# A change to a kernel

A Trainium2 kernel in Tile for eight cores. Each change is traced through the code before it is run; then its result is given, and at the end why.

## The inputs

From the reference program:

~~~python
D_MODEL = 1024
BATCH = 1
SEQ = 2048
DEPTH = 1
CHUNK = 64
D_MIX = 2 * D_MODEL
D_MLSTM = D_MIX // 2
D_CONV = D_MIX - D_MLSTM
N_HEADS = 4
HEAD_DIM = D_MLSTM // N_HEADS
CONV_WIDTH = 31
D_IN_PROJ = 5 * D_MLSTM + 2 * N_HEADS + 3 * D_CONV
EPS = 1e-6
M_INIT = -1e30
kernel_name = "hybrid_mlstm_conformer_conv_block"
_first_inputs = setup_float32
_narrow_inputs = setup_float32
_drawn_inputs = setup_float32
def setup_float32(seed: int = 0) -> dict:
    key = jax.random.key(0)
    ks = jax.random.split(key, 12)
    f32 = jnp.float32
    x = jax.random.normal(ks[0], (BATCH, SEQ, D_MODEL), f32)
    norm_g = 1.0 + 0.02 * jax.random.normal(ks[1], (DEPTH, D_MODEL), f32)
    w_in = jax.random.normal(ks[2], (DEPTH, D_MODEL, D_IN_PROJ), f32) * D_MODEL ** -0.5
    i_bias = 0.1 * jax.random.normal(ks[3], (DEPTH, N_HEADS), f32)
    f_bias = (jnp.linspace(3.0, 6.0, N_HEADS, dtype=f32)[None, :]
              + 0.1 * jax.random.normal(ks[4], (DEPTH, N_HEADS), f32))
    b_gates = jnp.concatenate([i_bias, f_bias], axis=-1)
    mh_norm_g = 1.0 + 0.02 * jax.random.normal(ks[5], (DEPTH, D_MLSTM), f32)
    conv_w = jax.random.normal(ks[6], (DEPTH, CONV_WIDTH, D_CONV), f32) * CONV_WIDTH ** -0.5
    conv_b = 0.02 * jax.random.normal(ks[7], (DEPTH, D_CONV), f32)
    conv_ln_g = 1.0 + 0.02 * jax.random.normal(ks[8], (DEPTH, D_CONV), f32)
    conv_ln_b = 0.02 * jax.random.normal(ks[9], (DEPTH, D_CONV), f32)
    w_out = jax.random.normal(ks[10], (DEPTH, D_MIX, D_MODEL), f32) * D_MIX ** -0.5
    final_norm_g = 1.0 + 0.02 * jax.random.normal(ks[11], (D_MODEL,), f32)
    return {"x": x, "norm_g": norm_g, "w_in": w_in, "b_gates": b_gates,
            "mh_norm_g": mh_norm_g, "conv_w": conv_w, "conv_b": conv_b,
            "conv_ln_g": conv_ln_g, "conv_ln_b": conv_ln_b, "w_out": w_out,
            "final_norm_g": final_norm_g}
def setup_float32(seed=0):
    import zlib
    import numpy as np
    out = dict(_first_inputs(seed))
    spreads = {}
    factors = {'norm_g': 2.764,
     'mh_norm_g': 7.209,
     'conv_b': 6.48,
     'conv_ln_g': 8.0,
     'conv_ln_b': 8.0,
     'final_norm_g': 2.828}
    for name, (base, spread) in spreads.items():
        noise = np.random.default_rng([zlib.crc32(name.encode()), seed]).standard_normal(out[name].shape)
        drawn = base * np.exp(spread * noise) if base else spread * noise
        out[name] = __import__('jax').numpy.asarray(drawn.astype(out[name].dtype))
    for name, factor in factors.items():
        out[name] = (out[name] * factor).astype(out[name].dtype)
    return out
def setup_float32(seed=0):
    out = dict(_narrow_inputs(seed))
    wider = {'mh_norm_g': 3.92, 'conv_ln_g': 5.44, 'conv_ln_b': 5.17, 'final_norm_g': 3.18}
    for name, times in wider.items():
        mean = out[name].mean()
        out[name] = (mean + times * (out[name] - mean)).astype(out[name].dtype)
    return out
def setup_float32(seed=0):
    import zlib
    import numpy as np
    out = dict(_drawn_inputs(seed))
    spreads = {}
    factors = {}
    for name, (base, spread) in spreads.items():
        noise = np.random.default_rng([zlib.crc32(name.encode()), seed]).standard_normal(out[name].shape)
        drawn = base * np.exp(spread * noise) if base else spread * noise
        out[name] = __import__('jax').numpy.asarray(drawn.astype(out[name].dtype))
    for name, factor in factors.items():
        out[name] = (out[name] * factor).astype(out[name].dtype)
    return out
def setup_inputs():
    return {k: jnp.asarray(v).astype(jnp.bfloat16) for k, v in setup_float32(0).items()}
~~~

## The kernel

This version passes the check below.

~~~python
import numpy as np
import ml_dtypes
import concourse.bass as bass
import concourse.tile as tile
from concourse import mybir
from concourse.libnrt import PhysicalAddress, get_dma_mask_from_physical, logical_to_physical_core_id
F32 = mybir.dt.float32
BF = mybir.dt.bfloat16
ACT = mybir.ActivationFunctionType
ALU = mybir.AluOpType
AX = mybir.AxisListType
GROUPS = [list(range(8))]
EPS = 1e-6
HC = ("core_a", "core_b")
def input_shard_spec():
    return {
        "conv_w": (None, None, HC),
        "conv_b": (None, HC),
        "conv_ln_g": (None, HC),
        "conv_ln_b": (None, HC),
        "mh_norm_g": (None, HC),
    }
def _const_tables():
    s = np.arange(128)
    idn = np.eye(128, dtype=np.float32)
    tri = (s[:, None] <= s[None, :]).astype(np.float32)
    neg = np.where(s[:, None] <= s[None, :], 0.0, -1e30).astype(np.float32)
    anti = np.zeros((128, 32), np.float32)
    for l in range(31):
        anti[30 - l, l] = 1.0
    mk = np.zeros((128, 16), np.float32)
    mk[s, s // 8] = 0.5
    f = np.concatenate([idn, tri, neg], 1)
    b = np.concatenate([idn, anti, mk], 1).astype(ml_dtypes.bfloat16)
    return f, b
def kernel(tc, ins, outs):
    nc = tc.nc
    pid = nc.partition_id()
    head = pid // 2
    half = pid % 2
    out = outs[0]
    x = ins["x"][0]
    win = ins["w_in"][0].rearrange("(k p) n -> p k n", p=128)
    wout_d = ins["w_out"][0].rearrange("(k p) n -> p k n", p=128)
    from contextlib import ExitStack
    with ExitStack() as es:
        P = es.enter_context(tc.tile_pool(name="main", bufs=1))
        XP = es.enter_context(tc.tile_pool(name="xp", bufs=2))
        WK = es.enter_context(tc.tile_pool(name="wk", bufs=2))
        SM = es.enter_context(tc.tile_pool(name="sm", bufs=1))
        PS = es.enter_context(tc.tile_pool(name="ps", bufs=8, space=bass.MemoryType.PSUM))
        DR = es.enter_context(tc.tile_pool(name="dr", bufs=1, space=bass.MemoryType.DRAM))
        def ps(shape, dt=F32):
            t = PS.tile([128, 512] if dt == F32 else [128, 1024], dt, tag="ps", name="ps")
            if len(shape) == 2:
                return t[:shape[0], :shape[1]]
            n = shape[1] * shape[2]
            return t[:shape[0], :n].rearrange("p (a b) -> p a b", b=shape[2])
        es.enter_context(tc.manual_schedule(engines={mybir.EngineType.PE, mybir.EngineType.DVE, mybir.EngineType.Activation, mybir.EngineType.Pool}))
        tf, tb = _const_tables()
        t_f = nc.inline_tensor(tf, name="ctabf")
        t_b = nc.inline_tensor(tb, name="ctabb")
        t_half = nc.inline_tensor(np.array([[0.0] * 128, [1.0] * 128], np.float32), name="chalf")
        def allgather(o, i, pat):
            with tc.collective(replica_groups=GROUPS, shared_outs=[o], sems=1) as cc:
                inc = cc.remote_dma_broadcast_einops(o, i, remote_sem=cc.sems[0], repeat=pat)
                cc.wait_inc(cc.sems[0], inc, acquire=[o])
        def alltoall(o, pairs, pat="R p S t -> S p R t"):
            with tc.collective(replica_groups=GROUPS, shared_outs=[o], sems=1) as cc:
                inc = 0
                for oo, ii in pairs:
                    inc += cc.remote_dma_broadcast_einops(oo, ii, remote_sem=cc.sems[0], rearrange=pat)
                cc.wait_inc(cc.sems[0], inc, acquire=[o])
        def rsqrt(o, i, n, p=128):
            nc.gpsimd.tensor_tensor(out=o, in0=i, in1=mhalf[:p, :n], op=ALU.pow)
        warm = P.tile([128, 512], BF, name="warm", tag="t_ct")
        nc.vector.memset(warm[:], 0.0)
        def warmup(n):
            pz = ps([128, 512])
            for i in range(n):
                nc.tensor.matmul(pz, warm[:, 0:128], warm[:], start=i == 0, stop=i == n - 1)
        warmup(6)
        onesf = P.tile([128, 128], F32, name="onesf")
        nc.vector.memset(onesf[:], 1.0)
        mhalf = SM.tile([128, 16], F32, name="mhalf")
        nc.vector.memset(mhalf[:], -0.5)
        va = P.tile([128, 8, 257], BF, name="va")
        nc.vector.memset(va[:, :, 256:257], 1.0)
        Z = SM.tile([128, 2, 48], BF, name="Z")
        nc.vector.memset(Z[:], 0.0)
        Pex = SM.tile([128, 9], F32, name="Pex")
        nc.vector.memset(Pex[:, 0:1], 0.0)
        gb = P.tile([128, 1024], BF, name="gb", tag="t_gb")
        nc.scalar.dma_start(gb[:], ins["norm_g"][0:1, :].partition_broadcast(128))
        cB = P.tile([128, 176], BF, name="cB")
        nc.scalar.dma_start(cB[:], t_b[:, :])
        idb, anti, mk = cB[:, 0:128], cB[:, 128:160], cB[:, 160:176]
        cwn = SM.tile([31, 256], BF, name="cwn")
        nc.scalar.dma_start(cwn[:], ins["conv_w"][0])
        xall = P.tile([128, 8, 1024], BF, name="xall", tag="xog")
        def xload(c):
            nc.sync.dma_start(xall[:, c, :], x[bass.ds(half * 1024 + c * 128, 128), :])
        wv = P.tile([128, 8, 261], BF, name="wv", tag="t_wv")
        nc.gpsimd.dma_start(wv[:, :, 256:261], win[:, :, bass.ds(head + 5120, 5)])
        xload(0)
        xload(1)
        xload(2)
        nc.sync.dma_start(wv[:, :, 0:256], win[:, :, bass.ds(head * 256 + 2048, 256)])
        xload(3)
        for c in range(4, 8):
            xload(c)
        hf = SM.tile([128, 1], F32, name="hf")
        nc.gpsimd.dma_start(hf[:], t_half[bass.ds(half, 1), :].rearrange("o p -> p o"))
        bgn = SM.tile([128, 2], BF, name="bgn")
        bgsrc = ins["b_gates"][0:1, :]
        nc.gpsimd.dma_start(bgn[:, 0:1], bgsrc[:, bass.ds(head, 1)].partition_broadcast(128))
        nc.gpsimd.dma_start(bgn[:, 1:2], bgsrc[:, bass.ds(head + 4, 1)].partition_broadcast(128))
        def wload(i, off):
            w = P.tile([128, 8, 256], BF, name=f"w{i}", tag=f"wog{i}")
            nc.sync.dma_start(w[:, :, :], win[:, :, bass.ds(head * 256 + off, 256)])
            return w
        pw = ps([128, 2, 32], BF)
        for m in range(2):
            nc.tensor.transpose(pw[:, m, 0:31], cwn[:, m * 128:(m + 1) * 128], anti[0:31, 0:31])
        uT = P.tile([128, 8, 1024], BF, name="uT")
        rs = SM.tile([128, 9, 3], F32, name="rs")
        G = SM.tile([128, 8, 2], F32, name="G")
        xs = [(xall[:, c, :], 128, 128 * c) for c in range(8)]
        xns = {}
        SPLIT = (0,)
        def xg(i):
            xt, n, _ = xs[i]
            xns[i] = XP.tile([128, 1024], BF, name="xn", tag="xn", bufs=3)
            nc.vector.tensor_tensor(xns[i][:n, :], xt[:n, :], gb[:n, :], ALU.mult)
        def sq(i):
            xt, n, _ = xs[i]
            junk = XP.tile([128, 1024], BF, name="junk", tag="junk")
            m = 560 if i in SPLIT else 1024
            nc.scalar.activation(junk[:n, :m], xt[:n, :m], ACT.Square, scale=1.0 / 32, accum_out=rs[:n, i, 0:1])
            if m < 1024:
                nc.vector.scalar_tensor_tensor(junk[:n, m:], xt[:n, m:], 1.0 / 1024, xt[:n, m:], ALU.mult, ALU.mult, accum_out=rs[:n, i, 2:3])
        def eps(i):
            n = xs[i][1]
            if i in SPLIT:
                nc.vector.scalar_tensor_tensor(rs[:n, i, 0:1], rs[:n, i, 0:1], EPS, rs[:n, i, 2:3], ALU.add, ALU.add)
            else:
                nc.vector.tensor_scalar(rs[:n, i, 0:1], rs[:n, i, 0:1], EPS, None, ALU.add)
            rsqrt(rs[:n, i, 1:2], rs[:n, i, 0:1], 1, n)
        def xn_(i):
            n = xs[i][1]
            nc.vector.tensor_scalar(xns[i][:n, :], xns[i][:n, :], rs[:n, i, 1:2], None, ALU.mult)
        def xT(i):
            _, n, col = xs[i]
            pa, pb = ps([128, 6, n], BF), ps([128, 2, n], BF)
            for k in range(8):
                nc.tensor.transpose(pa[:, k, :] if k < 6 else pb[:, k - 6, :], xns[i][:n, k * 128:(k + 1) * 128], idb[:n, :n])
            nc.vector.tensor_copy(uT[:, 0:6, col:col + n], pa)
            nc.scalar.copy(uT[:, 6:8, col:col + n], pb)
        def vproj(c):
            pv = ps([128, 261])
            for k in range(8):
                nc.tensor.matmul(pv, uT[:, k, 128 * c:128 * c + 128], wv[:, k, :], start=k == 0, stop=k == 7)
            nc.scalar.copy(va[:, c, 0:256], pv[:, 0:256])
            nc.scalar.copy(G[:, c, :], pv[:, 256:261:4])
        warmup(7)
        nc.vector.tensor_copy(Z[:, :, 8:39], pw[:, :, 0:31])
        zdr = DR.tile([256, 48], BF, name="zdr")
        nc.sync.dma_start(zdr[:].rearrange("(m p) k -> p m k", p=128), Z[:])
        sq(0)
        eps(0)
        xg(0)
        xn_(0)
        sq(1)
        eps(1)
        xg(1)
        wpad = P.tile([128, 16, 40], BF, name="wpad", tag="t_D")
        zv = zdr[:].rearrange("(g c) k -> c g k", c=16)
        for p_ in range(8):
            nc.sync.dma_start(wpad[p_::8, :, :], zv[:, :, 8 - p_:48 - p_])
        for c in range(8):
            if c + 2 < 8:
                sq(c + 2)
                if c > 1:
                    xg(c + 2)
            if c + 1 < 8 and c:
                xn_(c + 1)
            if not c:
                xn_(1)
            xT(c)
            if c < 1:
                warmup(1)
            if c + 2 < 8:
                eps(c + 2)
            if c < 2:
                xg(c + 2)
            if c:
                vproj(c - 1)
        vproj(7)
        wg = wload(0, 6152)
        wa = wload(1, 5128)
        cF = P.tile([128, 384], F32, name="cF")
        nc.sync.dma_start(cF[:], t_f[:, :])
        idf, tri, neg = cF[:, 0:128], cF[:, 128:256], cF[:, 256:384]
        wk = wload(2, 1024)
        Wb = P.tile([128, 16, 40, 16], BF, name="Wb", tag="t_wb")
        for g in range(16):
            nc.gpsimd.tensor_tensor(
                out=Wb[:, g, :, :],
                in0=wpad[:, g, :].unsqueeze(2).to_broadcast([128, 40, 16]),
                in1=mk.unsqueeze(1).to_broadcast([128, 40, 16]), op=ALU.mult)
        def projT(w, m, n0, nn):
            p = ps([128, nn])
            for k in range(8):
                nc.tensor.matmul(p, w[:, k, m * 128:(m + 1) * 128], uT[:, k, n0:n0 + nn], start=k == 0, stop=k == 7)
            return p
        nc.vector.tensor_tensor(G[:], G[:], bgn[:].unsqueeze(1).to_broadcast([128, 8, 2]), ALU.add)
        Gi, Gf = G[:, :, 0], G[:, :, 1]
        e1 = SM.tile([128, 8], F32, name="e1")
        nc.scalar.activation(e1[:], Gf, ACT.Abs)
        nc.scalar.activation(e1[:], e1[:], ACT.Exp, scale=-1.0)
        nc.scalar.activation(e1[:], e1[:], ACT.Ln, bias=1.0)
        lf = SM.tile([128, 8], F32, name="lf")
        nc.vector.scalar_tensor_tensor(lf[:], Gf, 0.0, e1[:], ALU.min, ALU.subtract)
        nc.vector.tensor_tensor_scan(Pex[:, 1:9], onesf[:, 0:8], lf[:], 0.0, ALU.mult, ALU.add)
        ct = P.tile([128, 2, 8, 128], BF, name="ct", tag="t_ct")
        cg = P.tile([128, 16, 132], BF, name="cg", tag="t_cg")
        def glu(m, n, mid=None):
            pg = projT(wg, m, 512 * n, 512)
            th = WK.tile([128, 512], BF, name="th", tag="th", bufs=3)
            nc.scalar.activation(th[:], pg, ACT.Tanh, scale=0.5)
            if mid:
                mid()
            pa = projT(wa, m, 512 * n, 512)
            nc.vector.scalar_tensor_tensor(
                ct[:, m, :, 64 * n:64 * n + 64].rearrange("c p j -> c j p"),
                th[:].rearrange("c (j p) -> c j p", p=8), 1.0,
                pa.rearrange("c (j p) -> c j p", p=8), ALU.add, ALU.mult)
            if n:
                for g in range(8 * m, 8 * m + 8):
                    (nc.gpsimd if m and g % 2 else nc.sync).dma_start(cg[:, g, 4:132], ct[16 * (g % 8):16 * (g % 8) + 16, g // 8, :, :])
        Fs = SM.tile([128, 9], F32, name="Fs")
        ap_ = SM.tile([128, 8], F32, name="ap_")
        aT = SM.tile([8, 128], F32, name="aT")
        adr = DR.tile([8, 128], F32, name="adr")
        cdr = DR.tile([8, 128], F32, name="cdr")
        def gates_f():
            pF = ps([128, 9])
            nc.tensor.matmul(pF, onesf[:], Pex[:], start=True, stop=False)
            nc.tensor.matmul(pF[:, 0:8], tri, lf[:], start=False, stop=True)
            nc.vector.tensor_copy(Fs[:], pF)
            nc.vector.tensor_tensor(ap_[:], Gi, Fs[:, 0:8], ALU.subtract)
        def gates_a():
            pA = ps([8, 128])
            nc.tensor.transpose(pA, ap_[:], idf)
            nc.vector.tensor_copy(aT[:], pA)
        glu(0, 0)
        glu(0, 1, gates_f)
        glu(1, 0, gates_a)
        pidv = nc.vector.partition_id()
        nc.scalar.dma_start(adr[:], aT[:])
        wzc = wload(3, 7176)
        wq = wload(4, 0)
        ar = P.tile([128, 1024], F32, name="ar", tag="t_ar")
        glu(1, 1)
        nc.scalar.dma_start(ar[:], adr[:].rearrange("(o c) t -> o (c t)", o=1).partition_broadcast(128))
        wo = P.tile([128, 16, 1024], BF, name="wout")
        hs = SM.tile([128, 64], BF, name="hs")
        hr = SM.tile([128, 8, 64], BF, name="hr")
        def halo_send():
            nc.scalar.copy(hs[:].rearrange("p (g j) -> p g j", j=4), cg[:, :, 128:132])
            allgather(hr[:], hs[:], "R p f -> S p R f")
        def halo_recv():
            nc.vector.tensor_scalar(cg[:, :, 0:4], hr[:, bass.ds(pidv // 2 * 2, 1), :].rearrange("p o (g j) -> p (o g) j", j=4), hf[:], None, ALU.mult)
        hm1 = SM.tile([128, 1], F32, name="hm1")
        nc.vector.tensor_scalar(hm1[:], hf[:], -1.0, 1e30, ALU.add, ALU.mult)
        cb = SM.tile([128, 256], BF, name="cb")
        nc.sync.dma_start(cb[:], ins["conv_b"][0:1, :].partition_broadcast(128))
        woz = P.tile([128, 8, 512], BF, name="woz")
        nc.sync.dma_start(woz[:, :, 0:256], win[:, :, bass.ds(head * 256 + 3072, 256)])
        nc.sync.dma_start(woz[:, :, 256:512], win[:, :, bass.ds(head * 256 + 4096, 256)])
        prm = SM.tile([128, 3, 2], BF, name="prm")
        for i, k in enumerate(("conv_ln_g", "conv_ln_b", "mh_norm_g")):
            nc.sync.dma_start(prm[:, i, :], ins[k][0].rearrange("(k p) -> p k", p=128))
        kT = P.tile([128, 2, 1024], BF, name="kT")
        kn = P.tile([128, 8, 256], BF, name="kn", tag="t_kn")
        kw1 = P.tile([128, 8, 256], BF, name="kw1", tag="t_kw")
        cm = P.tile([128, 1024], F32, name="cm", tag="t_cm")
        mlb = SM.tile([128, 8], F32, name="mlb")
        w1 = SM.tile([128, 8], F32, name="w1")
        so = SM.tile([128, 8], F32, name="so")
        for n in range(2):
            for m in range(2):
                p = projT(wk, m, 512 * n, 512)
                if m == 0:
                    nc.scalar.activation(kT[:, m, 512 * n:512 * n + 512], p, ACT.Copy, scale=1.0 / 16)
                else:
                    nc.vector.tensor_scalar(kT[:, m, 512 * n:512 * n + 512], p, 1.0 / 16, None, ALU.mult)
                if n == m == 0:
                    halo_send()
            if n == 0:
                nc.vector.tensor_tensor_scan(cm[:], ar[:], ar[:], -1e30, ALU.max, ALU.max)
                nc.vector.tensor_copy(mlb[:], cm[:].rearrange("p (c t) -> p c t", t=128)[:, :, 127])
                nc.vector.tensor_tensor(w1[:], ap_[:], mlb[:], ALU.subtract)
                nc.vector.tensor_tensor(so[:, 1:8], mlb[:, 0:7], mlb[:, 1:8], ALU.subtract)
                nc.scalar.activation(w1[:], w1[:], ACT.Exp)
                nc.scalar.activation(so[:, 1:8], so[:, 1:8], ACT.Exp)
                halo_recv()
        def kt(c):
            pk = ps([128, 2, 128], BF)
            for d in range(2):
                nc.tensor.transpose(pk[:, d, :], kT[:, d, c * 128:(c + 1) * 128], idb)
            nc.scalar.copy(kn[:, c, :], pk)
            nc.gpsimd.tensor_scalar(kw1[:, c, :], kn[:, c, :], w1[:, c:c + 1], None, ALU.mult)
        XL = P.tile([128, 16 * 515], BF, name="XL", tag="xog")
        Cb = XL[:, 0:4112].rearrange("p (c a b) -> p c a b", c=8, a=2)
        Cr8 = XL[:, 4112:8240].rearrange("p (r f) -> p r f", r=8)
        Cf = P.tile([128, 2, 2, 257], F32, name="Cf")
        Cx = P.tile([128, 516], BF, name="Cx")
        def rec(c, hooks=(None, None)):
            for d in range(2):
                pC = ps([128, 257])
                nc.tensor.matmul(pC, kw1[:, c, d * 128:(d + 1) * 128], va[:, c, :], start=True, stop=True)
                if c:
                    nc.vector.scalar_tensor_tensor(Cf[:, c % 2, d, :], Cf[:, 1 - c % 2, d, :], so[:, c:c + 1], pC, ALU.mult, ALU.add)
                else:
                    nc.scalar.copy(Cf[:, 0, d, :], pC)
                if hooks[d]:
                    hooks[d]()
            nc.scalar.copy(Cb[:, c + 1] if c < 7 else Cx[:, 0:514].rearrange("p (a b) -> p a b", a=2), Cf[:, c % 2])
        lng2 = SM.tile([128, 2, 2], F32, name="lng2")
        nc.vector.tensor_scalar(lng2[:], prm[:, 0:2, :], 0.5, None, ALU.mult)
        lng4 = SM.tile([128, 2, 2], F32, name="lng4")
        nc.vector.tensor_scalar(lng4[:], prm[:, 0:2, :], 0.25, None, ALU.mult)
        mhg = SM.tile([128, 2], F32, name="mhg")
        nc.vector.tensor_scalar(mhg[:], prm[:, 2, :], 0.5, None, ALU.mult)
        y = P.tile([128, 8, 256], BF, name="y", tag="t_y")
        st = SM.tile([128, 8, 2], F32, name="st")
        bss = SM.tile([128, 8, 2, 6], F32, name="bss")
        def bn(i, q0, q1):
            for q in range(q0, q1):
                nc.vector.bn_stats(bss[:, q, i, :], y[:, q, 128 * i:128 * i + 128])
        for b in range(4):
            p = ps([128, 512])
            for gi in range(4):
                g = 4 * b + gi
                for s in range(5):
                    nc.tensor.matmul(
                        p[:, gi * 128:(gi + 1) * 128], cg[:, g, 4 - s:132 - s],
                        Wb[:, g, 8 * s:8 * s + 8, :].rearrange("p q c -> p (q c)"),
                        start=s == 0, stop=s == 4)
            cs = slice(64 * b, 64 * b + 64)
            nc.vector.tensor_tensor(
                y[:, :, cs].rearrange("j q (g c) -> j g q c", c=16),
                p.rearrange("j (g q c) -> j g q c", q=8, c=16),
                cb[:, cs].rearrange("j (g c) -> j g c", c=16).unsqueeze(2).to_broadcast([128, 4, 8, 16]), ALU.add)
            kt(2 * b)
            kt(2 * b + 1)
            if b == 1:
                bn(0, 0, 5)
            elif b == 2:
                bn(0, 5, 8)
            elif b == 3:
                bn(1, 0, 8)
                for q in range(8):
                    nc.vector.bn_aggr(st[:, q, :], bss[:, q].rearrange("p i f -> p (i f)"))
            if b == 2:
                rec(0)
                rec(1)
        szc = P.tile([128, 2, 1024], BF, name="szc", tag="wog0")
        yn = P.tile([128, 8, 256], BF, name="yn", tag="wog1")
        cT = P.tile([128, 2, 1024], BF, name="cT", tag="wog2")
        rct = P.tile([128, 2, 1024], BF, name="rct", tag="wog3")
        rc = rct[:].rearrange("p m (P R t) -> p m P R t", P=2, R=8)
        cTs = cT[:].rearrange("p m (P S t) -> p m P S t", P=2, S=8)
        def zcproj(m, n):
            p = projT(wzc, m, 512 * n, 512)
            th = WK.tile([128, 512], BF, name="th", tag="th", bufs=3)
            nc.scalar.activation(th[:], p, ACT.Tanh, scale=0.5)
            return lambda: nc.vector.scalar_tensor_tensor(szc[:, m, 512 * n:512 * n + 512], th[:], 1.0, p, ALU.add, ALU.mult)
        z00 = zcproj(0, 0)
        sta = SM.tile([128, 4, 2, 16], F32, name="sta")
        allgather(sta[:].rearrange("p h a f -> p (h a) f"), st[:].rearrange("p q f -> p (q f)"), "R p f -> S p R f")
        rec(2)
        rec(3)
        z00()
        sv = sta[:, :, bass.ds(pidv % 2, 1), :].rearrange("p h o (q f) -> p f q (h o)", f=2)
        mv = SM.tile([128, 4, 8], F32, name="mv")
        dm = SM.tile([128, 8, 4], F32, name="dm")
        lr = SM.tile([128, 8], F32, name="lr")
        ln = (
            lambda: nc.vector.tensor_reduce(mv[:, 0, :], sv[:, 0], AX.X, ALU.add),
            lambda: nc.vector.scalar_tensor_tensor(dm[:], sv[:, 0], 4.0, mv[:, 0, :].unsqueeze(2).to_broadcast([128, 8, 4]), ALU.mult, ALU.subtract),
            lambda: nc.vector.tensor_tensor(dm[:], dm[:], dm[:], ALU.mult),
            lambda: nc.vector.scalar_tensor_tensor(dm[:], dm[:], 1.0 / 16, sv[:, 1], ALU.mult, ALU.add),
            lambda: nc.vector.tensor_reduce(mv[:, 1, :], dm[:], AX.X, ALU.add),
            lambda: nc.vector.tensor_scalar(mv[:, 1, :], mv[:, 1, :], 0.25, EPS, ALU.mult, ALU.add),
        )
        rec(4, (ln[0], ln[1]))
        z01 = zcproj(0, 1)
        rec(5, (ln[2], ln[3]))
        rec(6, (ln[4], ln[5]))
        rec(7)
        rsqrt(lr[:, 0:4], mv[:, 1, 0:4], 4)
        rsqrt(lr[:, 4:8], mv[:, 1, 4:8], 4)
        nc.vector.tensor_tensor(Cx[:, 514:516].bitcast(F32), cm[:, 1023:1024], Fs[:, 8:9], ALU.add)
        allgather(Cr8, Cx[:], "R p f -> S p R f")
        Cr = P.tile([128, 516], BF, name="Cr")
        nc.sync.dma_start(Cr[:].unsqueeze(1), Cr8[:, bass.ds(head * 2, 1), :])
        nc.vector.tensor_scalar(mv[:, 2, :], mv[:, 0, :], 0.25, None, ALU.mult)
        z01()
        z10 = zcproj(1, 0)
        for q in range(8):
            nc.vector.tensor_scalar(yn[:, q, :], y[:, q, :], mv[:, 2, q:q + 1], lr[:, q:q + 1], ALU.subtract, ALU.mult)
        z10()
        z11 = zcproj(1, 1)
        z11()
        qT = P.tile([128, 2, 1024], BF, name="qT")
        def qproj(m, n):
            p = projT(wq, m, 512 * n, 512)
            nc.scalar.copy(qT[:, m, 512 * n:512 * n + 512], p)
        def silu_t(m):
            pq = ps([128, 8, 128], BF)
            for q in range(8):
                nc.tensor.transpose(pq[:, q, :], yn[:, q, m * 128:(m + 1) * 128], idb)
            pt = pq.rearrange("p q j -> p j q")
            tv = XP.tile([128, 1024], BF, name="tv", tag="xn", bufs=3)
            nc.vector.tensor_scalar(tv[:].rearrange("p (j q) -> p j q", q=8), pt, lng4[:, 0, m:m + 1], lng4[:, 1, m:m + 1], ALU.mult, ALU.add)
            nc.vector.tensor_tensor(tv[:], tv[:], szc[:, m, :], ALU.mult)
            th2 = XP.tile([128, 1024], BF, name="th2", tag="junk")
            nc.scalar.activation(th2[:].rearrange("p (j q) -> p j q", q=8), pt, ACT.Tanh, scale=lng2[:, 0, m:m + 1], bias=lng2[:, 1, m:m + 1])
            return tv, th2
        def silu_d(m, tv, th2):
            nc.vector.tensor_scalar(th2[:], th2[:], 1.0, None, ALU.add)
            nc.vector.tensor_tensor(cT[:, m, :], th2[:], tv[:], ALU.mult)
        qproj(0, 0)
        s0 = silu_t(0)
        Mcb = SM.tile([128, 9], F32, name="Mcb")
        nc.vector.scalar_tensor_tensor(Mcb[:, 0:1], Cr[:, 514:516].bitcast(F32), hf[:], hm1[:], ALU.mult, ALU.add)
        nc.vector.tensor_scalar(cm[:], cm[:], Mcb[:, 0:1], None, ALU.max)
        nc.sync.dma_start(cdr[:].rearrange("c t -> (c t)").unsqueeze(0), cm[0:1, :])
        cmT = SM.tile([128, 8], F32, name="cmT")
        nc.sync.dma_start(cmT[:], cdr[:].rearrange("c t -> t c"))
        nc.vector.memset(wo[:, 0:16:4, 0:1], 0.0)
        for i in (2, 3, 0, 1):
            nc.sync.dma_start(wo[:, 4 * i:4 * i + 4, :], wout_d[:, 4 * i:4 * i + 4, :])
        fgb = P.tile([128, 1024], BF, name="fgb", tag="t_gb")
        nc.sync.dma_start(fgb[:], ins["final_norm_g"].rearrange("(o d) -> o d", o=1).partition_broadcast(128))
        nc.vector.tensor_copy(Mcb[:, 1:9], cm[:].rearrange("p (c t) -> p c t", t=128)[:, :, 127])
        al = SM.tile([128, 2, 8], F32, name="al")
        nc.vector.tensor_tensor(al[:, 0, 1:8], mlb[:, 0:7], Mcb[:, 1:8], ALU.subtract)
        nc.vector.tensor_scalar(al[:, 1, 1:8], Mcb[:, 1:8], Mcb[:, 0:1], -1.0, ALU.subtract, ALU.mult)
        nc.scalar.activation(al[:, :, 1:8], al[:, :, 1:8], ACT.Exp)
        cmv = cm[:].rearrange("p (c t) -> p c t", t=128)
        nm = P.tile([128, 8, 128], F32, name="nm", tag="t_ar")
        nc.vector.scalar_tensor_tensor(nm[:], cmv, -1.0, neg.unsqueeze(1).to_broadcast([128, 8, 128]), ALU.mult, ALU.add)
        D = P.tile([128, 8, 128], BF, name="D", tag="t_D")
        rb = P.tile([128, 8, 128], BF, name="rb", tag="t_rb")
        def dexp(c):
            nc.scalar.activation(D[:, c, :], nm[:, c, :], ACT.Exp, bias=ap_[:, c:c + 1])
        silu_d(0, *s0)
        qproj(1, 0)
        s1 = silu_t(1)
        silu_d(1, *s1)
        qproj(0, 1)
        qproj(1, 1)
        for c in range(4):
            dexp(c)
        qs = P.tile([128, 2, 1024], BF, name="qs", tag="t_kw")
        wT = P.tile([128, 8, 128], BF, name="wT")
        def rbexp(c):
            nc.scalar.activation(rb[:, c, :], cmv[:, c, :], ACT.Exp, scale=-1.0, bias=Mcb[:, c:c + 1])
        def scores(h4):
            p = ps([128, 4, 128])
            for ci in range(4):
                c = 4 * h4 + ci
                for d in range(2):
                    nc.tensor.matmul(p[:, ci, :], kT[:, d, c * 128:(c + 1) * 128], qT[:, d, c * 128:(c + 1) * 128], start=d == 0, stop=d == 1)
            nc.vector.tensor_tensor(wT[:, 4 * h4:4 * h4 + 4, :], D[:, 4 * h4:4 * h4 + 4, :], p, ALU.mult)
        def qsf(h4):
            cs = slice(512 * h4, 512 * h4 + 512)
            for d in range(2):
                nc.vector.tensor_tensor(qs[:, d, cs], qT[:, d, cs], rb[:, 4 * h4:4 * h4 + 4, :].rearrange("p c t -> p (c t)"), ALU.mult)
        cts = {}
        def cmb_t(c):
            t = cts[c] = WK.tile([128, 2, 257], BF, name="cmb")
            nc.scalar.activation(t[:], Cb[:, 0], ACT.Copy, scale=al[:, 1, c:c + 1])
        def cmb(c):
            t = cts[c]
            nc.vector.scalar_tensor_tensor(Cb[:, c], Cb[:, c], al[:, 0, c:c + 1], t[:], ALU.mult, ALU.add)
        ssq = SM.tile([128, 8], F32, name="ssqh")
        Dn = SM.tile([128, 8], F32, name="Dn")
        fac = SM.tile([128, 8], F32, name="fac")
        hmTt = P.tile([128, 2, 2, 8, 64], BF, name="hmTt", tag="t_cm")
        hmT = [hmTt[:, i] for i in range(2)]
        rh = [P.tile([128, 2, 8, 64], BF, name=f"rh{i}") for i in range(2)]
        thos, szs, hzs, pzs, ns = {}, {}, {}, {}, {}
        def oz(c):
            p = ps([128, 512])
            for k in range(8):
                nc.tensor.matmul(p, uT[:, k, 128 * c:128 * c + 128], woz[:, k, :], start=k == 0, stop=k == 7)
            tho = thos[c] = WK.tile([128, 512], BF, name="tho", tag="th", bufs=3)
            nc.scalar.activation(tho[:], p, ACT.Tanh, scale=0.5)
            pzs[c] = p
        def szf(c):
            tho, p = thos[c], pzs[c]
            sz = szs[c] = WK.tile([128, 256], BF, name="sz", bufs=3)
            nc.vector.scalar_tensor_tensor(sz[:], tho[:, 256:512], 1.0, p[:, 256:512], ALU.add, ALU.mult)
        def num(c):
            pn = ps([128, 257])
            nc.tensor.matmul(pn, wT[:, c, :], va[:, c, :], start=True, stop=False)
            for d in range(2):
                nc.tensor.matmul(pn, qs[:, d, c * 128:(c + 1) * 128], Cb[:, c, d, :], start=False, stop=d == 1)
            n_ = ns[c] = WK.tile([128, 256], BF, name="n_")
            nc.vector.scalar_tensor_tensor(n_[:], thos[c][:, 0:256], 1.0, pn[:, 0:256], ALU.add, ALU.mult)
            jk = WK.tile([128, 256], BF, name="jk")
            nc.scalar.activation(jk[:], n_[:], ACT.Square, scale=1.0 / 16, accum_out=ssq[:, c:c + 1])
            nc.vector.scalar_tensor_tensor(Dn[:, c:c + 1], pn[:, 256:257], pn[:, 256:257], em[:, c:c + 1], ALU.mult, ALU.max)
        def facf(c):
            sl = slice(c, c + 1)
            nc.vector.scalar_tensor_tensor(ssq[:, sl], Dn[:, sl], 4 * EPS, ssq[:, sl], ALU.mult, ALU.add)
            rsqrt(fac[:, sl], ssq[:, sl], 1)
        def hzf(c):
            hz = hzs[c] = WK.tile([128, 256], BF, name="hz", bufs=3)
            nc.vector.scalar_tensor_tensor(hz[:], ns[c][:], fac[:, c:c + 1], szs[c][:], ALU.mult, ALU.mult)
        def tr(c):
            hz = hzs[c]
            pt = ps([128, 2, 128], BF)
            for d in range(2):
                nc.tensor.transpose(pt[:, d, :], hz[:, d * 128:(d + 1) * 128], idb)
            hv = hmT[c // 4].rearrange("p d (c s) t -> p d c (s t)", s=2)
            nc.scalar.activation(hv[:, 0, c % 4, :], pt[:, 0, :], ACT.Copy, scale=mhg[:, 0:1])
            nc.scalar.activation(hv[:, 1, c % 4, :], pt[:, 1, :], ACT.Copy, scale=mhg[:, 1:2])
        def send(pi):
            alltoall(rh[pi][:], [(rh[pi][:, d], hmT[pi][:, d]) for d in range(2)])
        pp = {}
        def op_conv(pi, nh):
            p = pp[pi, nh] = ps([128, 512])
            res = pi and nh
            if res:
                nc.tensor.matmul(p, idb, xrt[:, pi, 512:1024], start=True, stop=False)
            for kt in range(8):
                l = rc[:, kt % 2, pi, 2 * (kt // 2):2 * (kt // 2) + 2, :].rearrange("p a t -> p (a t)")
                nc.tensor.matmul(p, l, wo[:, 8 + kt, nh * 512:(nh + 1) * 512], start=kt == 0 and not res, stop=False)
        def hm_a(pi):
            yft = P.tile([128, 2, 512], F32, name=f"yf{pi}", tag=("t_ct", "t_cg")[pi])
            yf, yf2 = yft[:, 0], yft[:, 1]
            s2 = SM.tile([128, 4], F32, name=f"s2{pi}")
            jk2 = XP.tile([128, 1024], BF, name="jk2", tag="junk")
            yo = P.tile([128, 1024], BF, name=f"yo{pi}", tag=("t_rb", "t_D")[pi])
            for nh in range(2):
                for kt in range(8):
                    l = rh[pi][:, kt % 2, 2 * (kt // 2):2 * (kt // 2) + 2, :].rearrange("p a t -> p (a t)")
                    nc.tensor.matmul(pp[pi, nh], l, wo[:, kt, nh * 512:(nh + 1) * 512], start=False, stop=kt == 7)
                if not pi and nh:
                    nc.vector.tensor_tensor(yf2, pp[pi, 1], xrt[:, pi, 512:1024], ALU.add)
                    pp[pi, 1] = yf2
                if nh == 0:
                    nc.vector.tensor_tensor(yf, pp[pi, 0], xrt[:, pi, 0:512], ALU.add)
                    nc.scalar.activation(jk2[:, 0:512], yf, ACT.Square, scale=1.0 / 32, accum_out=s2[:, 0:1])
                    nc.vector.tensor_tensor(yf, yf, fgb[:, 0:512], ALU.mult)
                    nc.vector.tensor_scalar(s2[:, 2:3], s2[:, 0:1], EPS, None, ALU.add)
                else:
                    nc.scalar.activation(jk2[:, 512:1024], pp[pi, 1], ACT.Square, scale=1.0 / 32, accum_out=s2[:, 1:2])
            nc.scalar.activation(s2[:, 1:2], s2[:, 1:2], ACT.Sqrt, bias=s2[:, 2:3])
            nc.vector.reciprocal(s2[:, 3:4], s2[:, 1:2])
            return yo, yf, s2
        def hm_b(pi, yo, yf, s2):
            nc.scalar.activation(yo[:, 0:512], yf, ACT.Copy, scale=s2[:, 3:4])
            nc.vector.scalar_tensor_tensor(yo[:, 512:1024], pp[pi, 1], s2[:, 3:4], fgb[:, 512:1024], ALU.mult, ALU.mult)
        og = [P.tile([128, 8, 1024], BF, name=f"og{i}", tag=("xog", "t_wb")[i]) for i in range(2)]
        SUBS = (range(0, 129, 32), (0, 8, 16, 32, 48, 64, 80, 96, 112, 128))
        SUBS = [list(zip(b[:-1], b[1:])) for b in SUBS]
        def gather(cc, pi, yo):
            o = og[pi]
            sems = cc.sems[pi * len(SUBS[0]):]
            for arm in tc.SwitchCoreId([mybir.EngineType.Pool, mybir.EngineType.SP], n=512):
                r = arm.logical % 8
                phys = [logical_to_physical_core_id(arm.logical - r + i, arm.node_id_4, trn_type="TRN2") for i in range(8)]
                masks = [get_dma_mask_from_physical(p, phys[0]) for p in phys]
                if r:
                    pa = PhysicalAddress.from_phys(phys[0], node_id=arm.node_id_4)
                    for j, (p0, p1) in enumerate(SUBS[pi]):
                        cc.remote_dma(o[p0:p1, r, :], yo[p0:p1, :], remote_sem=sems[j], pid=pa.pnc, routing_id=pa.rid, dma_engine_mask=masks[r])
                    continue
                if pi == 0:
                    cc.wait_entry_barrier(synchronizes=[og[0][:], og[1][:]])
                for a in range(2):
                    r0 = a * 1024 + pi * 512
                    nc.sync.dma_start(out[0, r0:r0 + 64, :], yo[64 * a:64 * a + 64, :])
                for j, (p0, p1) in enumerate(SUBS[pi]):
                    cc.wait_inc(sems[j], sum(m.bit_count() for m in masks[1:]), acquire=[o[p0:p1]])
                    r0 = (p0 // 64) * 1024 + pi * 512 + 64
                    nc.sync.dma_start(
                        out[0, r0:r0 + 448, :].rearrange("(R i) d -> i R d", R=7)[p0 % 64:p0 % 64 + p1 - p0],
                        o[p0:p1, 1:, :])
        alltoall(rct[:], [(rc[:, m, pi], cTs[:, m, pi]) for m in range(2) for pi in range(2)])
        oz(0)
        scores(0)
        nc.vector.tensor_scalar(Cb[:, 0], Cr[:, 0:514].rearrange("p (a b) -> p a b", a=2), hf[:], None, ALU.mult)
        for c in range(4):
            rbexp(c)
        cmb_t(1)
        cmb(1)
        qsf(0)
        for c in range(4, 8):
            dexp(c)
        em = SM.tile([128, 8], F32, name="em")
        nc.vector.tensor_tensor(em[:], Fs[:, 0:8], cmT[:], ALU.add)
        nc.scalar.activation(em[:], em[:], ACT.Exp, scale=-2.0)
        szf(0)
        oz(1)
        scores(1)
        cmb_t(2)
        cmb(2)
        szf(1)
        xrt = P.tile([128, 2, 1024], BF, name="xrt", tag="t_kn")
        for pi in range(2):
            for a in range(2):
                nc.sync.dma_start(xrt[64 * a:64 * a + 64, pi, :], x[bass.ds(pid * 64 + (a * 1024 + pi * 512), 64), :])
        for c in range(8):
            if c + 2 < 7:
                cmb_t(c + 3)
            if c + 2 < 8:
                oz(c + 2)
            if c > 1:
                tr(c - 2)
            num(c)
            if c + 2 < 7:
                cmb(c + 3)
            if c == 5:
                op_conv(0, 0)
            if c == 6:
                op_conv(0, 1)
                sqd = SM.tile([128, 1], F32, name="sqd")
                nc.scalar.activation(sqd[:], onesf[:, 0:1], ACT.Sqrt)
            facf(c)
            if c + 2 < 8:
                szf(c + 2)
            hzf(c)
            if c < 2:
                rbexp(2 * c + 4)
                rbexp(2 * c + 5)
            if c == 1:
                qsf(1)
            if c == 5:
                send(0)
        with tc.collective(replica_groups=GROUPS, shared_outs=[og[0][:], og[1][:], rh[1][:]], sems=sum(map(len, SUBS)) + 1) as cc:
            y0 = hm_a(0)
            tr(6)
            tr(7)
            inc = 0
            for d in range(2):
                inc += cc.remote_dma_broadcast_einops(rh[1][:, d], hmT[1][:, d], remote_sem=cc.sems[-1], rearrange="R p S t -> S p R t")
            cc.wait_inc(cc.sems[-1], inc, acquire=[rh[1][:]])
            hm_b(0, *y0)
            op_conv(1, 0)
            op_conv(1, 1)
            gather(cc, 0, y0[0])
            y1 = hm_a(1)
            hm_b(1, *y1)
            gather(cc, 1, y1[0])
~~~

## The check

Each version is built for the chip and then run in the instruction-level simulator with its race detector on. The run must end, and the outputs must be finite and agree with the reference within bounds. A version can fail by a data race, a semaphore race, a deadlock, NaN or inf, wrong values, a read of memory that it has not written, or a refusal by the build. The simulator fills memory that was never written with NaN and refuses most reads of bytes that still belong to an earlier tile. Tile gives a tile its slot at its first write; tiles of one tag take their slots in the order in which the code first writes them, while other ready work may be reordered; a deadlock over slots is found when the kernel is built. The race detector takes semaphore waits and drains, with what follows from them, as order. Queue order serves between TensorE's matmuls and transposes, except in the row-tile case below; on another engine it does not order a compute instruction's write after an earlier compute instruction's read, whatever the distance. It also counts as data races, when nothing orders them, two engines on one PSUM bank and 32-partition quadrant, reads included; two matmuls from different row tiles of one tiling mode into one bank and quadrant; and two Pool instructions in which different Q7 cores both read or both write the same 16 partitions, the cores being counted from each operand's start partition. A wait on an engine's compute instruction covers its earlier compute instructions. Most reads of SBUF or PSUM bytes last written under another tensor's name are refused, padding included.

## Change 1, to the kernel above

~~~diff
--- before.py
+++ after.py
@@ -459,10 +459,6 @@
             nc.scalar.activation(D[:, c, :], nm[:, c, :], ACT.Exp, bias=ap_[:, c:c + 1])
         silu_d(0, *s0)
         qproj(1, 0)
-        s1 = silu_t(1)
-        silu_d(1, *s1)
-        qproj(0, 1)
-        qproj(1, 1)
         for c in range(4):
             dexp(c)
         qs = P.tile([128, 2, 1024], BF, name="qs", tag="t_kw")
@@ -593,24 +589,27 @@
                     nc.sync.dma_start(
                         out[0, r0:r0 + 448, :].rearrange("(R i) d -> i R d", R=7)[p0 % 64:p0 % 64 + p1 - p0],
                         o[p0:p1, 1:, :])
-        alltoall(rct[:], [(rc[:, m, pi], cTs[:, m, pi]) for m in range(2) for pi in range(2)])
-        oz(0)
         scores(0)
-        nc.vector.tensor_scalar(Cb[:, 0], Cr[:, 0:514].rearrange("p (a b) -> p a b", a=2), hf[:], None, ALU.mult)
         for c in range(4):
             rbexp(c)
         cmb_t(1)
+        qproj(0, 1)
+        qproj(1, 1)
+        oz(0)
+        nc.vector.tensor_scalar(Cb[:, 0], Cr[:, 0:514].rearrange("p (a b) -> p a b", a=2), hf[:], None, ALU.mult)
         cmb(1)
         qsf(0)
-        for c in range(4, 8):
-            dexp(c)
         em = SM.tile([128, 8], F32, name="em")
         nc.vector.tensor_tensor(em[:], Fs[:, 0:8], cmT[:], ALU.add)
         nc.scalar.activation(em[:], em[:], ACT.Exp, scale=-2.0)
         szf(0)
+        cmb_t(2)
+        for c in range(4, 8):
+            dexp(c)
         oz(1)
         scores(1)
-        cmb_t(2)
+        for c in range(4, 8):
+            rbexp(c)
         cmb(2)
         szf(1)
         xrt = P.tile([128, 2, 1024], BF, name="xrt", tag="t_kn")
@@ -636,12 +635,14 @@
             facf(c)
             if c + 2 < 8:
                 szf(c + 2)
+            if c == 1:
+                s1 = silu_t(1)
             hzf(c)
-            if c < 2:
-                rbexp(2 * c + 4)
-                rbexp(2 * c + 5)
             if c == 1:
                 qsf(1)
+            if c == 2:
+                silu_d(1, *s1)
+                alltoall(rct[:], [(rc[:, m, pi], cTs[:, m, pi]) for m in range(2) for pi in range(2)])
             if c == 5:
                 send(0)
         with tc.collective(replica_groups=GROUPS, shared_outs=[og[0][:], og[1][:], rh[1][:]], sems=sum(map(len, SUBS)) + 1) as cc:
~~~

### Trace

1. The diff, hunk by hunk.
 - Hunk 1 removes `s1 = silu_t(1)`, `silu_d(1, *s1)`, `qproj(0, 1)` and `qproj(1, 1)` from before the `dexp` loop. Touched: `yn`, `szc`, tags "xn" and "junk", `cT[:, 1]`, `qT[:, :, 512:1024]`, PSUM tag "ps".
 - Hunk 2 removes the rct `alltoall`. It moves `oz(0)` and the DVE write of `Cb[:, 0]` below `scores(0)`, the four `rbexp` and `cmb_t(1)`, and places the two `qproj` between. It moves `dexp(4..7)` after `szf(0)` and `cmb_t(2)`. It adds `rbexp(4..7)` after `scores(1)`.
 - Hunk 3 puts `silu_t(1)` into trip c == 1, drops the in-loop `rbexp`, and puts `silu_d(1)` and the `alltoall` into trip c == 2.

2. `qT`. Does a score read a half that has not been projected? `scores(0)` takes c = 0..3, that is columns 0:512, which `qproj(0, 0)` and `qproj(1, 0)` wrote before the `dexp` loop. `scores(1)` takes columns 512:1024, and both `qproj(·, 1)` stand above it. `qsf(0)` uses 0:512 only, and `qsf(1)` comes at c == 1. All halves are written first.

3. `D` and `rb`. `scores(0)` needs `D[:, 0:4]`, written by the loop in hunk 1. `scores(1)` needs `D[:, 4:8]`, and `dexp(4..7)` now stands before `oz(1)` and `scores(1)`. `qsf(0)` needs `rb[:, 0:4]`, from the four `rbexp`. `qsf(1)` needs `rb[:, 4:8]`, now written ahead of the loop. `cm` is last read by these `rbexp`; `hmTt` shares tag "t_cm" and is first written by `tr(0)` at c == 2, which is later on the same engine and under Tile's release of `cm`. This closes.

4. The moved convolution half. `silu_t(1)` at c == 1 reads `yn` (tag "wog1") and `szc[:, 1, :]` (tag "wog0", written by `z10()` and `z11()`); no later tile takes either tag. "xn" has 3 slots and holds only `tv` of m = 0 and m = 1 by then. "junk" has 2: `th2` of m = 0, then of m = 1; `jk2` follows later, when the m = 0 copy has been read by `silu_d(0)`. `silu_d(1)` at c == 2 writes `cT[:, 1]`, and the `alltoall` reads both halves right after it. `op_conv(0, 0)` reads `rc` at c == 5. The receive into `rct` is acquired before that, so the order write, send, read holds.

5. PSUM slots. The longest-held banks are those of `oz`, kept in `pzs[c]` until `szf(c)`. At c == 1 live banks may be that of `oz(3)`, `num(1)` and the `pq` of `silu_t(1)`, plus short ones. `szf(3)` comes before `silu_t(1)`, and `pq` is released by one DVE and one ACT read that follow it directly. That is well under 8 slots. For "th", 3 slots: at trip c, `tho` of c, c+1 and c+2 are live, and that of c−1 was read by `num(c-1)`. No cycle of waits appears.

6. The moved write of `Cb[:, 0]`. The new order is:
 `scores(0)`; `rbexp(0..3)`; `cmb_t(1)`; `qproj(0, 1)`; `qproj(1, 1)`; `oz(0)`; `nc.vector.tensor_scalar(Cb[:, 0], Cr[:, 0:514]..., hf[:], None, ALU.mult)`; `cmb(1)`.
 What does `cmb_t(1)` read? Its body is `nc.scalar.activation(t[:], Cb[:, 0], ACT.Copy, scale=al[:, 1, c:c + 1])`. Its input is `Cb[:, 0]`, that is `XL[:, 0:514]`, 1028 bytes in each partition.

7. Does any earlier line write `XL[:, 0:514]`? `rec(c)` writes `Cb[:, c + 1]` for c < 7: rec(0) writes `Cb[:, 1]`, columns 514:1028; rec(3) writes `Cb[:, 4]`; rec(6) writes `Cb[:, 7]`; rec(7) goes to `Cx`. The third allgather fills `Cr8`, columns 4112:8240. Nothing writes columns 0:514 before the moved `tensor_scalar`. The DMA from `Cr8` goes to `Cr`, which is another tile.

8. Could the dependency tracker or the scheduler put the write first? Dependencies are traced in program order, so the later DVE write becomes a write after the ACT read: it waits for `cmb_t(1)`, not the reverse. ACT and DVE are under `manual_schedule`, so each keeps its written order. On the old order the write preceded `cmb_t(1)`; that is exactly the relation lost. `cmb_t(2)` and later ones do follow the write.

9. What do the bytes hold? `XL` has tag "xog" in a bufs=1 pool, the slot used by `xall`. Columns 0:514 lie on `xall[:, 0, 0:514]`, loaded by `xload(0)` under `xall`'s name. So the read meets bytes that were last written under another tensor's name, and the simulator refuses it. Without that refusal, `t` would hold x scaled by `al`, and `cmb(1)` would carry it into `Cb[:, 1]`, giving wrong values; the refusal comes earlier.

10. Operands elsewhere are unchanged in form, so no engine or memory rule is newly in play, and the ACT read is ordered against the DVE write, so it is no race. The one fault is certain on every schedule: `cmb_t(1)` reads `Cb[:, 0]` ahead of its only writer. The forecast is a refused read of another tile's bytes, on every core, once ACT reaches `cmb_t(1)`.

Verdict before the run: it reads memory that it has not written, or goes out of bounds (chance of passing: 3 in 100).

### Result

The version read memory that it had not written, or went out of bounds.

~~~text
concourse.bass_interp.WorkerFailure: Worker process crashed during simulation: 1 (exit code 1), 2 (exit code 1), 3 (exit code 1), 4 (exit code 1), 5 (exit code 1), 6 (exit code 1), 7 (exit code 1), 8 (exit code 1)
Worker 1 raised RuntimeError: Attempt to read data for sbuf tensor XL_662 (id: 72) accessed memory that's potentially conflicting with
- xall_145 (line 100, id: 15)
(The other workers' errors are in this exception's `raised`, and on stderr.)
~~~

## Trying a fix

Step 9 found this fault: the message's `XL_662` is the buffer behind `Cb[:, 0]`, read by `cmb_t(1)`, and `xall_145` is the earlier holder of tag "xog". The repair must trace the only writer of `Cb[:, 0]` before `cmb_t(1)`.

~~~diff
--- before.py
+++ after.py
@@ -593,9 +593,9 @@
         for c in range(4):
             rbexp(c)
+        nc.vector.tensor_scalar(Cb[:, 0], Cr[:, 0:514].rearrange("p (a b) -> p a b", a=2), hf[:], None, ALU.mult)
         cmb_t(1)
         qproj(0, 1)
         qproj(1, 1)
         oz(0)
-        nc.vector.tensor_scalar(Cb[:, 0], Cr[:, 0:514].rearrange("p (a b) -> p a b", a=2), hf[:], None, ALU.mult)
         cmb(1)
         qsf(0)
~~~

`cmb_t(1)` becomes a read after the DVE write and waits for it. The lines crossed, `cmb_t(1)`, two `qproj` and `oz(0)`, issue nothing on DVE, so every engine keeps its written order; no tile or PSUM slot is added. `Cr` was already needed for `Mcb`, so no wait cycle arises. The remaining risk is a fault hidden behind the refusal, such as in the late `rct` exchange; its send, receive and `op_conv(0, 0)` order looks sound. Chance of passing: 88 in 100.

The patched version passed the check.

The pass confirms the forecast and that the refused read was `cmb_t(1)`'s: only that read's order against the DVE write changed. The patch cures the fault. It gives up only the later place of the `Cb[:, 0]` write; ACT, and the `qproj` copies behind `cmb_t(1)`, now wait for that write. The other moves stay, and no second place needs mending. The patched version was not run on a chip.

## Why change 1 failed

Tile takes dependencies from the order in which the code writes the accesses, so a read traced above its only writer gets no edge from it. That such a read is refused comes from the stated check and the message. Before the change the `tensor_scalar` stood above `cmb_t(1)`. On a chip, by the code (not run), `cmb_t(1)` would scale bytes of x and `cmb(1)` would add them into `Cb[:, 1]`, giving wrong values wherever `al[:, 1, 1]` is not negligible.

The trace in hindsight. The forecast before the first run was right, and steps 7, 8 and 9 decided it. Step 5 is false in one clause: the banks of `oz` are not the longest held, since `szf` frees each within the trip that fills it (those of `oz(0)` and `oz(1)` before the loop), while `op_conv(0, 0)` at c == 5 and `op_conv(0, 1)` at c == 6 keep theirs in `pp` until `hm_a(0)` after the loop. Its count for c == 1 does not depend on that. The pass of the patched version settles, for the simulator, the conclusions of steps 2 to 5: the moved `qproj`, `dexp`, `rbexp`, `silu_t(1)`, `silu_d(1)` and rct `alltoall` keep in it the order that the change gave them.

To carry over. When a write and a helper call are moved past each other, open the helper's body and check that every slice it reads, such as `Cb[:, 0]`, still has its writer earlier in the code, above all in a tile that reuses another's slot.
